# A change to a kernel

A Trainium2 kernel in Tile for eight cores. Each change is traced through the code before it is run; then its result is given, and at the end why.

## The inputs

From the reference program:

~~~python
D_MODEL = 1024
BATCH = 1
SEQ = 512
DEPTH = 1
CHUNK = 64
N_LEFT_CHUNKS = 8
BAND = (N_LEFT_CHUNKS + 1) * CHUNK
HEAD_DIM = 64
N_HEADS_A = 8
N_HEADS_B = 8
WIDTH_A = N_HEADS_A * HEAD_DIM
WIDTH_B = N_HEADS_B * HEAD_DIM
POOL_WINDOWS = (2, 4, 8, 16)
N_POOL_GROUPS = len(POOL_WINDOWS)
POOL_GROUP_DIM = D_MODEL // 8
WIDTH_C = N_POOL_GROUPS * POOL_GROUP_DIM
N_BRANCHES = 3
MAX_REL_DIST = 2 * CHUNK
REL_TABLE = MAX_REL_DIST + CHUNK
D_FF = 2816
CONV_WIDTH = 3
Q_BLOCK = 128
EPS = 1e-6
IN_SIZES = (WIDTH_A, WIDTH_A, WIDTH_A, WIDTH_B, WIDTH_B, WIDTH_B, WIDTH_C,
            N_BRANCHES * D_MODEL)
IN_COLS = sum(IN_SIZES)
IN_SPLITS = [int(v) for v in np.cumsum(IN_SIZES)[:-1]]
kernel_name = "hybrid_chunk_causal_gated_branches"
_drawn_inputs = setup_float32
def setup_float32(seed: int = 0) -> dict:
    key = jax.random.key(0)
    ks = jax.random.split(key, 20)
    f32 = jnp.float32
    n = lambda k, shape, s: jax.random.normal(k, shape, f32) * s
    L = DEPTH
    return {
        "x": n(ks[0], (BATCH, SEQ, D_MODEL), 1.0),
        "norm_mix": 1.0 + n(ks[1], (L, D_MODEL), 0.05),
        "w_in": n(ks[2], (L, D_MODEL, IN_COLS), D_MODEL ** -0.5),
        "b_gate": n(ks[3], (L, N_BRANCHES * D_MODEL), 0.1),
        "q_norm_a": 1.0 + n(ks[4], (L, HEAD_DIM), 0.05),
        "k_norm_a": 1.0 + n(ks[5], (L, HEAD_DIM), 0.05),
        "rel_bias_a": n(ks[6], (L, N_HEADS_A, REL_TABLE), 0.5),
        "w_pool": n(ks[7], (L, N_POOL_GROUPS, POOL_GROUP_DIM, POOL_GROUP_DIM), POOL_GROUP_DIM ** -0.5),
        "pool_scale": 1.0 + n(ks[8], (L, WIDTH_C), 0.1),
        "w_branch_a": n(ks[9], (L, WIDTH_A, D_MODEL), WIDTH_A ** -0.5),
        "w_branch_b": n(ks[10], (L, WIDTH_B, D_MODEL), WIDTH_B ** -0.5),
        "w_branch_c": n(ks[11], (L, WIDTH_C, D_MODEL), WIDTH_C ** -0.5),
        "w_out": n(ks[12], (L, D_MODEL, D_MODEL), D_MODEL ** -0.5),
        "norm_ffn": 1.0 + n(ks[13], (L, D_MODEL), 0.05),
        "w_up": n(ks[14], (L, D_MODEL, 2 * D_FF), D_MODEL ** -0.5),
        "conv_w": n(ks[15], (L, CONV_WIDTH, 2 * D_FF), CONV_WIDTH ** -0.5),
        "conv_b": n(ks[16], (L, 2 * D_FF), 0.02),
        "w_down": n(ks[17], (L, D_FF, D_MODEL), D_FF ** -0.5),
    }
def setup_float32(seed=0):
    import zlib
    import numpy as np
    out = dict(_drawn_inputs(seed))
    spreads = {}
    factors = {'q_norm_a': 8.0, 'k_norm_a': 8.0, 'conv_b': 4.229}
    for name, (base, spread) in spreads.items():
        noise = np.random.default_rng([zlib.crc32(name.encode()), seed]).standard_normal(out[name].shape)
        drawn = base * np.exp(spread * noise) if base else spread * noise
        out[name] = __import__('jax').numpy.asarray(drawn.astype(out[name].dtype))
    for name, factor in factors.items():
        out[name] = (out[name] * factor).astype(out[name].dtype)
    return out
def setup_inputs():
    return {k: jnp.asarray(v).astype(jnp.bfloat16) for k, v in setup_float32(0).items()}
~~~

## The kernel

This version passes the check below.

~~~python
import ml_dtypes
import numpy as np
import concourse.bass as bass
from concourse import mybir
AF = mybir.ActivationFunctionType
ALU = mybir.AluOpType
AX = mybir.AxisListType
BF = mybir.dt.bfloat16
FH = mybir.dt.float16
F32 = mybir.dt.float32
ALL = ("core_a", "core_b", "hbm")
G = [list(range(8))]
S = 512
D = 1024
EPS = 1e-6
FT = ((0, 128), (128, 128), (256, 96))
def input_shard_spec():
    return {
        "rel_bias_a": (None, ALL, None),
        "b_gate": (None, ALL),
        "pool_scale": (None, ALL),
        "w_down": (None, None, ALL),
    }
def _consts():
    n = np.arange(128)
    eye = (n[:, None] == n[None, :]).astype(np.float32)
    anti = (n[:, None] == 127 - n[None, :]).astype(np.float32)
    tri = np.where(n[:, None] >= n[None, :], -8.0, 0.0)
    strict = np.where(n[:, None] >= n[None, :], -1e30, 0.0)
    chunk = np.where((n[:, None] < 64) & (n[None, :] >= 64), -1e30, 0.0)
    return eye.astype(ml_dtypes.bfloat16), np.concatenate([anti, tri, strict, chunk], 1).astype(ml_dtypes.bfloat16)
def _bands():
    out = np.zeros((8, 128, 384), np.float32)
    t = np.arange(128)
    for c in range(8):
        win = (2, 4, 8, 16)[c // 2]
        for blk, first in ((0, True), (1, False)):
            cnt = np.minimum(t + 1, win) if first else np.full(128, win)
            inside = (t[:, None] <= t[None, :]) & (t[:, None] > t[None, :] - win)
            out[c, :, blk * 128:(blk + 1) * 128] = inside / cnt[None, :] - np.eye(128)
        out[c, :, 256:384] = ((t[:, None] - 128) > t[None, :] - win) / win
    return out.astype(np.float16)
def kernel(tc, ins, outs):
    nc = tc.nc
    out = outs[0]
    pid = nc.partition_id()
    eye, csts = _consts()
    eye_d = nc.inline_tensor(eye, "kc_eye")
    cst_d = nc.inline_tensor(csts, "kc_consts")
    band_d = nc.inline_tensor(_bands(), "kc_bands")
    ET = mybir.EngineType
    def mm(o, l, r, start=True, stop=True):
        return nc.tensor.matmul(o, l, r, start=start, stop=stop)
    with tc.sbuf_pool(name="sb", bufs=1) as sb, tc.psum_pool(name="ps", bufs=4) as psp, \
            tc.tile_pool(name="dr", bufs=1, space=bass.MemoryType.DRAM) as dr, \
            tc.sbuf_pool(name="wk", bufs=2) as wk, \
            tc.manual_schedule(engines={ET.PE, ET.Activation, ET.DVE, ET.SP, ET.Pool}):
        def pg(shape, dt=F32):
            return psp.tile(shape, dt, name="bank_g", tag="g")
        def pz(shape, dt=F32):
            return psp.tile(shape, dt, name="bank_z", tag="z")
        x = ins["x"]
        w_in = ins["w_in"][0].rearrange("(t p) c -> p t c", p=128)
        nc.scalar.preload_act_table_set("natural_log_exp_and_others")
        xt = sb.tile([128, 4, D], BF, name="xt")
        rows1 = sb.tile([8, 128], BF, name="rows1")
        idb = sb.tile([128, 128], BF, name="idb")
        cst = sb.tile([128, 512], BF, name="cst")
        band = sb.tile([128, 384], FH, name="band")
        wqkv = sb.tile([128, 8, 3, 2, 64], BF, name="wqkv")
        wu = sb.tile([128, 8, 128], BF, name="wu")
        wg = sb.tile([128, 8, 384], BF, name="wg")
        erow = sb.tile([1, 512], BF, name="erow")
        rows = sb.tile([16, 128], BF, name="rows")
        ext = dr.tile([1, 512], BF, name="ext")
        hk = sb.tile([128, 384], BF, name="hk")
        wp = sb.tile([128, 64], BF, name="wp")
        crow = sb.tile([8, 352], BF, name="crow")
        xo = sb.tile([64, D], BF, name="xo")
        def ldw(xx):
            for br in range(2):
                nc.sync.dma_start(out=wqkv[:, :, xx, br, :],
                                  in_=w_in[:, :, bass.ds(pid * 64 + (br * 1536 + xx * 512), 64)])
        nc.scalar.dma_start(out=rows1[:], in_=ins["norm_mix"][0].rearrange("(t p) -> t p", p=128))
        nc.scalar.dma_start(out=idb[:], in_=eye_d[:, :])
        nc.gpsimd.dma_start(out=erow[0:1, 64:256], in_=ins["rel_bias_a"][0])
        nc.gpsimd.memset(rows[:], 0.0)
        nc.gpsimd.dma_start(out=rows[0:1, 0:64], in_=ins["q_norm_a"][:, :])
        nc.gpsimd.dma_start(out=rows[1:2, 0:64], in_=ins["k_norm_a"][:, :])
        nc.gpsimd.dma_start(out=rows[2:3, 0:64], in_=ins["pool_scale"][:, :])
        nc.gpsimd.dma_start(out=rows[3:6, :], in_=ins["b_gate"][0].rearrange("(t p) -> t p", p=128))
        nc.gpsimd.dma_start(out=rows[6:14, :], in_=ins["norm_ffn"][0].rearrange("(t p) -> t p", p=128))
        nc.gpsimd.memset(erow[0:1, 0:64], 0.0)
        nc.gpsimd.tensor_copy(erow[0:1, 256:512], erow[0:1, 255:256].broadcast_to([1, 256]))
        nc.gpsimd.dma_start(out=ext[:], in_=erow[:])
        for i in range(4):
            nc.sync.dma_start(out=xt[:, i, :], in_=x[0, 128 * i:128 * (i + 1), :])
        ldw(0)
        ldw(1)
        ldw(2)
        nc.sync.dma_start(out=cst[:], in_=cst_d[:, :])
        nc.sync.dma_start(out=wu[:], in_=w_in[:, :, bass.ds((pid // 2) * 128 + 3072, 128)])
        e0 = ext[0:1, 0:384]
        nc.sync.dma_start(out=hk[:], in_=bass.AP(tensor=e0.tensor, offset=e0.offset, ap=[[1, 128], [1, 384]]))
        for h in range(2):
            nc.sync.dma_start(out=wg[:, 4 * h:4 * h + 4], in_=w_in[:, 4 * h:4 * h + 4, bass.ds(pid * 384 + 3584, 384)])
        nc.sync.dma_start(out=band[:], in_=band_d[bass.ds(pid, 1), :, :].rearrange("o p c -> p (o c)"))
        nc.sync.dma_start(out=wp[:], in_=ins["w_pool"][0, bass.ds(pid // 2, 1), :, bass.ds((pid % 2) * 64, 64)]
                          .rearrange("o c e -> c (o e)"))
        fill = sb.tile([128, 640], BF, name="fill")
        nc.vector.memset(fill[:, 0:128], -8.0)
        nc.vector.memset(fill[:, 384:640], 1.0)
        eps = sb.tile([128, 1], F32, name="eps")
        nc.vector.memset(eps[:], EPS)
        nc.vector.memset(fill[:, 128:256], 1.0 / 64)
        nc.vector.memset(fill[:, 256:384], 1.0 / 1024)
        I = idb[:]
        J = cst[:, 0:128]
        TRI = cst[:, 128:256]
        STRICT = cst[:, 256:384]
        CHUNK = cst[:, 384:512]
        NEG8 = fill[:, 0:128]
        ON64 = fill[:, 128:256]
        ON1K = fill[:, 256:384]
        ONE = fill[:, 384:640]
        def warm(n, cols=512):
            for _ in range(n):
                wps = pg([128, 512])
                mm(wps[:, 0:cols], fill[:, 0:128], fill[:, 0:cols])
        warm(6)
        hT = sb.tile([128, 8, S], FH, name="hT")
        qps = pg([128, S])
        kps = pg([128, S])
        ss = sb.tile([128, 4], F32, name="ss")
        rs = sb.tile([128, 4], F32, name="rs")
        rhl = sb.tile([128, 2, 4], BF, name="rhl")
        rbs = sb.tile([128, S], F32, name="rbs")
        vec1 = sb.tile([128, 8], F32, name="vec1")
        tps = {}
        def stage_a(i):
            junk = wk.tile([128, D], BF, name="junk", bufs=1)
            nc.scalar.activation(junk[:], xt[:, i, :], AF.Square, scale=1.0 / 32, accum_out=ss[:, i:i + 1])
        def stage_t(i):
            tps[i] = pz([128, 8, 128], BF)
            for k in range(8):
                nc.tensor.transpose(tps[i][:, k, :], xt[:, i, 128 * k:128 * k + 128], I)
        def stage_e(i):
            nc.vector.tensor_tensor(hT[:, :, 128 * i:128 * i + 128], tps[i][:],
                                    vec1[:].unsqueeze(2).broadcast_to([128, 8, 128]), ALU.mult)
        def stage_q(i, xx, dst):
            sl = slice(128 * i, 128 * i + 128)
            for k in range(8):
                mm(dst[:, sl], wqkv[:, k, xx], hT[:, k, sl], k == 0, k == 7)
        vp1 = pg([128, 8])
        mm(vp1[:], rows1[:], idb[0:8, 0:8])
        nc.vector.tensor_copy(vec1[:], vp1[:])
        for i in range(4):
            stage_a(i)
            stage_t(i)
            stage_e(i)
        nc.scalar.activation(rs[:], ss[:], AF.Ln, bias=eps[:])
        nc.scalar.activation(rs[:], rs[:], AF.Exp, scale=-0.5)
        nc.gpsimd.tensor_copy(rhl[:, 0], rs[:])
        nc.gpsimd.tensor_tensor(rhl[:, 1], rs[:], rhl[:, 0], ALU.subtract)
        for i in range(3):
            stage_q(i, 0, qps)
            stage_q(i, 1, kps)
        rb = pg([128, S])
        for i in range(4):
            for u in range(2):
                mm(rb[:, 128 * i:128 * i + 128], rhl[:, u, i:i + 1].broadcast_to([128, 128]), I, u == 0, u == 1)
        nc.scalar.copy(rbs[:], rb[:])
        stage_q(3, 0, qps)
        stage_q(3, 1, kps)
        qsc = sb.tile([128, S], FH, name="qsc")
        ksc = sb.tile([128, S], FH, name="ksc")
        nc.vector.tensor_tensor(qsc[:], qps[:], rbs[:], ALU.mult)
        nc.vector.tensor_tensor(ksc[:], kps[:], rbs[:], ALU.mult)
        vp = pz([128, 16], BF)
        nc.tensor.transpose(vp[:], rows[:], I[0:16, 0:16])
        vec = sb.tile([128, 16], F32, name="vec")
        nc.vector.tensor_copy(vec[:], vp[:])
        gffn = vec[:, 6:14]
        nbg = sb.tile([128, 3], F32, name="nbg")
        nc.gpsimd.tensor_scalar_mul(nbg[:], vec[:, 3:6], 0.5)
        psc = sb.tile([64, 1], F32, name="psc")
        nc.gpsimd.tensor_scalar_mul(psc[:], vec[0:64, 2:3], 0.5)
        gq = sb.tile([64, 1], F32, name="gq")
        nc.gpsimd.tensor_scalar_mul(gq[:], vec[0:64, 0:1], 0.125)
        gk = vec[0:64, 1:2]
        wb = []
        for n, nm in enumerate(("w_branch_c", "w_branch_b", "w_branch_a")):
            t = sb.tile([128, 4, D], BF, name=f"wb{n}")
            src = ins[nm][0].rearrange("(t p) d -> p t d", p=128)
            for h in range(2):
                nc.sync.dma_start(out=t[:, 2 * h:2 * h + 2], in_=src[:, 2 * h:2 * h + 2])
            wb.append(t)
        wo = sb.tile([128, 8, D], BF, name="wo")
        for h in range(4):
            nc.sync.dma_start(out=wo[:, 2 * h:2 * h + 2, :],
                              in_=ins["w_out"][0, 256 * h:256 * h + 256, :].rearrange("(t p) d -> p t d", p=128))
        nc.sync.dma_start(out=xo[:], in_=x[0, bass.ds(pid * 64, 64), :])
        nc.sync.dma_start(out=crow[0:6, :],
                          in_=ins["conv_w"][0].rearrange("j (h c) -> h j c", h=2)[:, :, bass.ds(pid * 352, 352)])
        nc.sync.dma_start(out=crow[6:8, :],
                          in_=ins["conv_b"][0].rearrange("(h c) -> h c", h=2)[:, bass.ds(pid * 352, 352)])
        sq = sb.tile([64, 2, S], BF, name="sq")
        rr = sb.tile([128, S], F32, name="rr")
        qa = sb.tile([64, S], FH, name="qa")
        ka = sb.tile([64, S], FH, name="ka")
        zs, zc, sp, ws = {}, {}, {}, {}
        def W(j):
            return S - 128 * j
        def z_mm(j, last):
            mm(zs[j][:, 0:W(j)], ksc[64:128, 128 * j:128 * j + 128], qsc[64:128, 128 * j:S], True, False)
            mm(zs[j][:, 0:128], I, STRICT, False, last)
        def b_z(j):
            zs[j] = pz([128, S])
            z_mm(j, True)
        def b_min(j):
            zc[j] = wk.tile([128, S], F32, name="zc", tag="f32w", bufs=5)
            nc.vector.tensor_scalar_min(zc[j][:, 0:W(j)], zs[j][:, 0:W(j)], 320.0)
        def b_e(j):
            nc.scalar.activation(zc[j][:, 0:W(j)], zc[j][:, 0:W(j)], AF.Exp, scale=0.125)
        def b_l(j):
            nc.scalar.activation(zc[j][:, 0:W(j)], zc[j][:, 0:W(j)], AF.Ln, bias=1.0)
        def b_sp(j):
            sp[j] = sb.tile([128, S], BF, name=f"sp{j}")
            nc.vector.scalar_tensor_tensor(sp[j][:, 0:W(j)], zs[j][:, 0:W(j)], 0.125, zc[j][:, 0:W(j)],
                                           ALU.mult, ALU.max)
        def b_c(j):
            z_mm(j, False)
            mm(zs[j][:, 0:W(j)], TRI, sp[j][:, 0:W(j)], False, j == 3)
            for jj in range(j + 1, 4):
                mm(zs[j][:, 128 * (jj - j):W(j)], NEG8, sp[jj][:, 0:W(jj)], False, jj == 3)
        def b_w(j):
            ws[j] = sb.tile([128, S], BF, name=f"w{j}")
            nc.scalar.activation(ws[j][:, 0:W(j)], zs[j][:, 0:W(j)], AF.Exp, scale=0.125)
        st, pm, pts = {}, {}, {}
        def a_s(i):
            n = 128 * (i + 1)
            st[i] = pg([128, S])
            s_ = st[i]
            mm(s_[:, 0:n], qa[:, 128 * i:128 * i + 128], ka[:, 0:n], True, False)
            mm(s_[:, 128 * i:n], hk[:, 0:128], J, False, False)
            if i > 0:
                mm(s_[:, 128 * (i - 1):128 * i], hk[:, 128:256], J, False, False)
            if i > 1:
                mm(s_[:, 0:128 * (i - 1)], hk[0:1, 256:384], ONE[0:1, 0:128 * (i - 1)], False, False)
            mm(s_[:, 128 * i + 64:n], I, CHUNK[:, 64:128], False, True)
        nms, sms = {}, {}
        def a_max(i):
            nms[i] = wk.tile([128, 1], F32, name="nm", bufs=4)
            nc.vector.tensor_reduce(nms[i][:], st[i][:, 0:128 * (i + 1)], AX.X, ALU.max, negate=True)
        def a_exp(i):
            n = 128 * (i + 1)
            pm[i] = wk.tile([128, S], BF, name="p", bufs=4)
            sms[i] = wk.tile([128, 1], F32, name="sm", bufs=4)
            nc.scalar.activation(pm[i][:, 0:n], st[i][:, 0:n], AF.Exp, bias=nms[i][:], accum_out=sms[i][:])
        def a_nrm(i):
            n = 128 * (i + 1)
            nc.vector.reciprocal(sms[i][:], sms[i][:])
            nc.vector.tensor_scalar_mul(pm[i][:, 0:n], pm[i][:, 0:n], sms[i][:])
        def a_t(i):
            pt = pg([128, 4, 128], BF)
            for j in range(i + 1):
                nc.tensor.transpose(pt[:, j, :], pm[i][:, 128 * j:128 * j + 128], I)
            pts[i] = wk.tile([128, 4, 128], BF, name="pts", bufs=4)
            nc.vector.tensor_copy(pts[i][:, 0:i + 1], pt[:, 0:i + 1])
        def a_pv(i):
            for j in range(i + 1):
                mm(oap[:, 128 * i:128 * i + 128], vv[:, j, 0:64], pts[i][:, j, :], j == 0, j == i)
        gt = sb.tile([128, 3, S], BF, name="gt")
        gps = {}
        def g_mm(b, k0, k1):
            if k0 == 0:
                gps[b] = pg([128, S])
            for k in range(k0, k1):
                mm(gps[b][:], wg[:, k, 128 * b:128 * b + 128], hT[:, k, :], k == 0, k == 7)
        gsc = sb.tile([128, 3, S], FH, name="gsc")
        def g_r(b):
            nc.vector.tensor_tensor(gsc[:, b, :], gps[b][:], rbs[:], ALU.mult)
        def g_t(b):
            nc.scalar.activation(gt[:, b, :], gsc[:, b, :], AF.Tanh, scale=0.5, bias=nbg[:, b:b + 1])
        def xchg(dst, src, stream, **kw):
            with tc.collective(replica_groups=G, shared_outs=[dst], sems=1, stream=stream) as cc:
                (recv,) = cc.sems
                inc = cc.remote_dma_broadcast_einops(dst, src, remote_sem=recv, **kw)
                cc.wait_inc(recv, inc, acquire=[dst])
        vv = sb.tile([128, 4, 128], BF, name="vv")
        uu = sb.tile([128, 4, 128], BF, name="uu")
        def v_mm(ps, i, w):
            sl = slice(128 * i, 128 * i + 128)
            for k in range(8):
                mm(ps[:, i, :], hT[:, k, sl], w(k), k == 0, k == 7)
        def v_w(k):
            return wqkv[:, k, 2]
        def u_w(k):
            return wu[:, k, :]
        vps = pg([128, 4, 128])
        v_mm(vps, 0, v_w)
        v_mm(vps, 1, v_w)
        nc.scalar.activation(sq[:, 0], qsc[0:64, :], AF.Square)
        nc.scalar.activation(sq[:, 1], ksc[0:64, :], AF.Square)
        b_z(0)
        b_z(1)
        b_min(0)
        b_e(0)
        b_min(1)
        v_mm(vps, 2, v_w)
        v_mm(vps, 3, v_w)
        b_z(2)
        b_z(3)
        sps = pg([128, S])
        mm(sps[0:64, :], ON64[0:64, 0:64], sq[:, 0])
        mm(sps[64:128, :], ON64[0:64, 0:64], sq[:, 1])
        b_l(0)
        nc.scalar.activation(rr[:], sps[:], AF.Ln, bias=eps[:])
        nc.scalar.activation(rr[:], rr[:], AF.Exp, scale=-0.5)
        b_e(1)
        b_l(1)
        b_min(2)
        b_min(3)
        for i in range(4):
            nc.vector.tensor_scalar_mul(vv[:, i, :], vps[:, i, :], rs[:, i:i + 1])
        ups = pg([128, 4, 128])
        for i in range(4):
            v_mm(ups, i, u_w)
        nc.vector.scalar_tensor_tensor(qa[:], qsc[0:64, :], gq[:], rr[0:64, :], ALU.mult, ALU.mult)
        nc.vector.scalar_tensor_tensor(ka[:], ksc[0:64, :], gk, rr[64:128, :], ALU.mult, ALU.mult)
        b_e(2)
        b_l(2)
        b_e(3)
        b_l(3)
        b_sp(0)
        b_sp(1)
        for i in range(4):
            nc.scalar.activation(uu[:, i, :], ups[:, i, :], AF.Copy, scale=rs[:, i:i + 1])
        b_sp(2)
        b_sp(3)
        a_s(3)
        a_s(2)
        a_max(3)
        g_mm(0, 0, 4)
        a_exp(3)
        a_max(2)
        a_exp(2)
        b_c(3)
        b_c(2)
        a_nrm(3)
        a_nrm(2)
        b_w(3)
        b_w(2)
        g_mm(0, 4, 8)
        g_r(0)
        a_s(1)
        a_s(0)
        a_max(1)
        a_max(0)
        a_exp(1)
        a_exp(0)
        b_c(1)
        b_c(0)
        b_w(1)
        b_w(0)
        nc.scalar.preload_act_table_set("silu_and_others")
        a_nrm(1)
        a_nrm(0)
        oap = psp.tile([64, S], F32, name="oap", tag="z")
        a_t(3)
        a_t(2)
        a_t(1)
        a_t(0)
        g_mm(1, 0, 8)
        g_r(1)
        ops_ = pz([64, S])
        for j in range(4):
            mm(ops_[:, 128 * j:S], vv[:, j, 64:128], ws[j][:, 0:W(j)], j == 0, j == 3)
        oa = sb.tile([64, S], BF, name="oa")
        ob = sb.tile([64, S], BF, name="ob")
        oc = sb.tile([64, S], BF, name="oc")
        nc.vector.tensor_scalar_mul(ob[:], ops_[:], 0.5)
        def o_xchg(n, o):
            orv = sb.tile([64, 8, 64], BF, name=f"orv{n}")
            xchg(orv[:], o[:].rearrange("p (c s) -> p c s", c=8), f"o{n}", rearrange="R p S s -> S p R s")
            return orv
        ovb = o_xchg(1, ob)
        for i in range(4):
            a_pv(i)
        nc.vector.tensor_scalar_mul(oa[:], oap[:], 0.5)
        ova = o_xchg(2, oa)
        g_t(0)
        g_t(1)
        g_mm(2, 0, 8)
        g_r(2)
        g_t(2)
        gr = sb.tile([128, 8, 3, 64], BF, name="gr")
        xchg(gr[:], gt[:].rearrange("p b (c s) -> p b c s", c=8), "g", rearrange="R p b S s -> S p R b s")
        pp = pg([128, S])
        for i in range(4):
            sl = slice(128 * i, 128 * i + 128)
            mm(pp[:, sl], uu[:, i, :], band[:, 0:128] if i == 0 else band[:, 128:256], True, i == 0)
            if i:
                mm(pp[:, sl], uu[:, i - 1, :], band[:, 256:384], False, True)
        pl = sb.tile([128, S], BF, name="pl")
        nc.vector.tensor_copy(pl[:], pp[:])
        mp = pg([64, S])
        mm(mp[:], wp[:], pl[:])
        nc.vector.tensor_scalar_mul(oc[:], mp[:], psc[:])
        ovc = o_xchg(0, oc)
        gv = gr[:].rearrange("p r b s -> p (r b) s")
        parts = {}
        def okt_(n, orv):
            k_ = sb.tile([128, 8, 352], BF, name="okt", tag="late0") if n == 2 else sb.tile([128, 4, 64], BF, name=f"okt{n}")
            if n == 2:
                k_ = k_[:].rearrange("p t c -> p (t c)")[:, 0:256].rearrange("p (t c) -> p t c", t=4)
            nc.vector.tensor_copy(k_[0:64], orv[:, 0::2, :])
            nc.vector.tensor_copy(k_[64:128], orv[:, 1::2, :])
            return k_
        ys = {}
        for n, orv in ((1, ovb), (2, ova), (0, ovc)):
            k_ = okt_(n, orv)
            y = pg([128, 8, 64])
            for t in range(8):
                for j in range(4):
                    mm(y[:, t, :], wb[n][:, j, 128 * t:128 * t + 128], k_[:, j, :], j == 0, j == 3)
            ys[n] = y
        w_up = ins["w_up"][0].rearrange("(t p) c -> p t c", p=128)
        wug = sb.tile([128, 8, 352], BF, name="wug", tag="late0")
        wuv = sb.tile([128, 8, 352], BF, name="wuv")
        for h in range(2):
            hs_ = slice(4 * h, 4 * h + 4)
            nc.sync.dma_start(out=wug[:, hs_], in_=w_up[:, hs_, bass.ds(pid * 352, 352)])
            nc.sync.dma_start(out=wuv[:, hs_], in_=w_up[:, hs_, bass.ds(pid * 352 + 2816, 352)])
        wd = sb.tile([128, 3, 8, 128], BF, name="wd")
        wdv = ins["w_down"][0].rearrange("(r f) c -> f r c", f=352)
        for i, (o, n) in enumerate(FT):
            nc.sync.dma_start(out=wd[0:n, i], in_=wdv[o:o + n])
        warm(4)
        for n, b in ((1, 1), (2, 0), (0, 2)):
            m_ = sb.tile([128, 8, 64], BF, name=f"m{n}")
            nc.vector.scalar_tensor_tensor(m_[:], gv[:, 8 * b:8 * b + 8, :], 1.0, ys[n][:], ALU.add, ALU.mult)
            parts[n] = m_
            if n == 2:
                nc.vector.tensor_tensor(parts[1][:], parts[1][:], parts[2][:], ALU.add)
        mt = sb.tile([128, 8, 64], BF, name="mt")
        nc.vector.tensor_tensor(mt[:], parts[1][:], parts[0][:], ALU.add)
        x2 = pg([128, 8, 64])
        for t in range(8):
            mm(x2[:, t, :], xo[:, 128 * t:128 * t + 128], I[0:64, 0:64], True, False)
            for k in range(8):
                mm(x2[:, t, :], wo[:, k, 128 * t:128 * t + 128], mt[:, k, :], False, k == 7)
        sq2 = sb.tile([128, 8, 64], BF, name="sq2")
        nc.scalar.preload_act_table_set("natural_log_exp_and_others")
        nc.scalar.activation(sq2[:], x2[:], AF.Square)
        x2g = sb.tile([128, 8, 64], F32, name="x2g")
        nc.vector.tensor_tensor(x2g[:], x2[:], gffn.unsqueeze(2).broadcast_to([128, 8, 64]), ALU.mult)
        warm(2)
        s2 = pz([128, 64])
        for t in range(8):
            mm(s2[:], ON1K, sq2[:, t, :], t == 0, t == 7)
        r2 = sb.tile([128, 64], F32, name="r2")
        nc.scalar.activation(r2[:], s2[:], AF.Ln, bias=eps[:])
        nc.scalar.activation(r2[:], r2[:], AF.Exp, scale=-0.5)
        h2 = sb.tile([128, 8, 64], FH, name="h2")
        nc.vector.tensor_tensor(h2[:], x2g[:], r2[:].unsqueeze(1).broadcast_to([128, 8, 64]), ALU.mult)
        h2T = sb.tile([128, 8, S], FH, name="h2T")
        xchg(h2T[:].rearrange("p t (c s) -> p t c s", c=8), h2[:], "h", repeat="R p t s -> S p t R s")
        x2b = sb.tile([128, 8, 64], BF, name="x2b")
        nc.scalar.copy(x2b[:], x2[:])
        nc.scalar.preload_act_table_set("silu_and_others")
        x2r = sb.tile([128, 8, 64], BF, name="x2r")
        xchg(x2r[:], x2b[:], "x", rearrange="R p S s -> S p R s")
        cv = sb.tile([128, 3, 8], F32, name="cv")
        for i, (o, n) in enumerate(FT):
            cp = pz([128, 8], BF)
            nc.tensor.transpose(cp[0:n, :], crow[:, o:o + n], I[0:8, 0:8])
            nc.vector.tensor_copy(cv[0:n, i, :], cp[0:n, :])
        warm(9)
        dps = pz([128, 4, 128])
        us, acts, ags = {}, {}, {}
        def up(i, half, wt):
            o, n = FT[i]
            u = pg([128, S])
            for k in range(8):
                mm(u[0:n, :], wt[:, k, o:o + n], h2T[:, k, :], k == 0, k == 7)
            c_ = wk.tile([128, S], F32, name=f"c{half}", tag="f32w", bufs=5)
            b0 = 3 * half
            nc.scalar.activation(c_[0:n, :], u[0:n, :], AF.Identity, scale=cv[0:n, i, b0 + 2:b0 + 3],
                                 bias=cv[0:n, i, 6 + half:7 + half])
            nc.vector.scalar_tensor_tensor(c_[0:n, 1:S], u[0:n, 0:S - 1], cv[0:n, i, b0 + 1:b0 + 2],
                                           c_[0:n, 1:S], ALU.mult, ALU.add)
            nc.vector.scalar_tensor_tensor(c_[0:n, 2:S], u[0:n, 0:S - 2], cv[0:n, i, b0:b0 + 1],
                                           c_[0:n, 2:S], ALU.mult, ALU.add)
            return c_
        def glu(i, cg, cu):
            o, n = FT[i]
            sg = wk.tile([128, S], F32, name="sg", tag="f32w", bufs=5)
            nc.scalar.activation(sg[0:n, :], cg[0:n, :], AF.Silu)
            act = wk.tile([128, S], BF, name="act")
            nc.vector.tensor_tensor(act[0:n, :], sg[0:n, :], cu[0:n, :], ALU.mult)
            ag = sb.tile([128, 8, S], BF, name=f"ag{i}")
            xchg(ag[0:n], act[0:n, :], f"a{i}", repeat="R p s -> S p R s")
            ags[i] = ag
        def down(i):
            o, n = FT[i]
            for sblk in range(4):
                for r in range(8):
                    mm(dps[:, sblk, :], ags[i][0:n, r, 128 * sblk:128 * sblk + 128], wd[0:n, i, r, :], False,
                       i == 2 and r == 7 and sblk == 3)
        cg = up(0, 0, wug)
        cu = up(0, 1, wuv)
        glu(0, cg, cu)
        for sblk in range(4):
            mm(dps[:, sblk, :], x2r[:].rearrange("p r s -> p (r s)")[:, 128 * sblk:128 * sblk + 128], I,
               sblk == 0, False)
        cg = up(1, 0, wug)
        cu = up(1, 1, wuv)
        glu(1, cg, cu)
        cg = up(2, 0, wug)
        cu = up(2, 1, wuv)
        glu(2, cg, cu)
        down(0)
        down(1)
        warm(6)
        down(2)
        fo = sb.tile([128, 4, 128], BF, name="fo")
        nc.vector.tensor_copy(fo[:], dps[:])
        fin = sb.tile([128, 4, 8, 128], BF, name="fin")
        xchg(fin[:], fo[:], "f", repeat="R p b d -> S p b R d")
        nc.sync.dma_start(out=out[0].rearrange("(b p) d -> p b d", p=128), in_=fin[:].rearrange("p b r d -> p b (r d)"))
~~~

## The check

Each version is built for the chip and then run in the instruction-level simulator with its race detector on. The run must end, and the outputs must be finite and agree with the reference within bounds. A version can fail by a data race, a semaphore race, a deadlock, NaN or inf, wrong values, a read of memory that it has not written, or a refusal by the build. The simulator fills memory that was never written with NaN and refuses most reads of bytes that still belong to an earlier tile. Tile gives a tile its slot at its first write; tiles of one tag take their slots in the order in which the code first writes them, while other ready work may be reordered; a deadlock over slots is found when the kernel is built.

## Change 1, to the kernel above

~~~diff
--- before.py
+++ after.py
@@ -2,6 +2,7 @@
 import numpy as np
 import concourse.bass as bass
 from concourse import mybir
+from concourse.replica_groups import get_cc_xor_peer_info
 AF = mybir.ActivationFunctionType
 ALU = mybir.AluOpType
 AX = mybir.AxisListType
@@ -199,6 +200,13 @@
         for h in range(4):
             nc.sync.dma_start(out=wo[:, 2 * h:2 * h + 2, :],
                               in_=ins["w_out"][0, 256 * h:256 * h + 256, :].rearrange("(t p) d -> p t d", p=128))
+        w_up = ins["w_up"][0].rearrange("(t p) c -> p t c", p=128)
+        wug = sb.tile([128, 8, 352], BF, name="wug")
+        wuv = sb.tile([128, 8, 352], BF, name="wuv")
+        for h in range(2):
+            hs_ = slice(4 * h, 4 * h + 4)
+            nc.sync.dma_start(out=wug[:, hs_], in_=w_up[:, hs_, bass.ds(pid * 352, 352)])
+            nc.sync.dma_start(out=wuv[:, hs_], in_=w_up[:, hs_, bass.ds(pid * 352 + 2816, 352)])
         nc.sync.dma_start(out=xo[:], in_=x[0, bass.ds(pid * 64, 64), :])
         nc.sync.dma_start(out=crow[0:6, :],
                           in_=ins["conv_w"][0].rearrange("j (h c) -> h j c", h=2)[:, :, bass.ds(pid * 352, 352)])
@@ -338,15 +346,31 @@
             nc.scalar.activation(uu[:, i, :], ups[:, i, :], AF.Copy, scale=rs[:, i:i + 1])
         b_sp(2)
         b_sp(3)
+        def o_xchg(n, o):
+            orv = sb.tile([64, 8, 64], BF, name=f"orv{n}")
+            xchg(orv[:], o[:].rearrange("p (c s) -> p c s", c=8), f"o{n}", rearrange="R p S s -> S p R s")
+            return orv
         a_s(3)
         a_s(2)
         a_max(3)
+        pp = pg([128, S])
+        for i in range(4):
+            sl = slice(128 * i, 128 * i + 128)
+            mm(pp[:, sl], uu[:, i, :], band[:, 0:128] if i == 0 else band[:, 128:256], True, i == 0)
+            if i:
+                mm(pp[:, sl], uu[:, i - 1, :], band[:, 256:384], False, True)
+        pl = sb.tile([128, S], BF, name="pl")
+        nc.vector.tensor_copy(pl[:], pp[:])
         g_mm(0, 0, 4)
         a_exp(3)
         a_max(2)
         a_exp(2)
         b_c(3)
         b_c(2)
+        mp = pg([64, S])
+        mm(mp[:], wp[:], pl[:])
+        oc = sb.tile([64, S], BF, name="oc")
+        nc.vector.tensor_scalar_mul(oc[:], mp[:], psc[:])
         a_nrm(3)
         a_nrm(2)
         b_w(3)
@@ -373,126 +397,120 @@
         a_t(0)
         g_mm(1, 0, 8)
         g_r(1)
+        g_mm(2, 0, 8)
+        g_r(2)
+        ovc = o_xchg(0, oc)
+        g_t(0)
+        g_t(1)
+        g_t(2)
+        gr = sb.tile([128, 8, 3, 64], BF, name="gr")
+        xchg(gr[:], gt[:].rearrange("p b (c s) -> p b c s", c=8), "g", rearrange="R p b S s -> S p R b s")
         ops_ = pz([64, S])
         for j in range(4):
             mm(ops_[:, 128 * j:S], vv[:, j, 64:128], ws[j][:, 0:W(j)], j == 0, j == 3)
         oa = sb.tile([64, S], BF, name="oa")
         ob = sb.tile([64, S], BF, name="ob")
-        oc = sb.tile([64, S], BF, name="oc")
         nc.vector.tensor_scalar_mul(ob[:], ops_[:], 0.5)
-        def o_xchg(n, o):
-            orv = sb.tile([64, 8, 64], BF, name=f"orv{n}")
-            xchg(orv[:], o[:].rearrange("p (c s) -> p c s", c=8), f"o{n}", rearrange="R p S s -> S p R s")
-            return orv
         ovb = o_xchg(1, ob)
         for i in range(4):
             a_pv(i)
         nc.vector.tensor_scalar_mul(oa[:], oap[:], 0.5)
         ova = o_xchg(2, oa)
-        g_t(0)
-        g_t(1)
-        g_mm(2, 0, 8)
-        g_r(2)
-        g_t(2)
-        gr = sb.tile([128, 8, 3, 64], BF, name="gr")
-        xchg(gr[:], gt[:].rearrange("p b (c s) -> p b c s", c=8), "g", rearrange="R p b S s -> S p R b s")
-        pp = pg([128, S])
-        for i in range(4):
-            sl = slice(128 * i, 128 * i + 128)
-            mm(pp[:, sl], uu[:, i, :], band[:, 0:128] if i == 0 else band[:, 128:256], True, i == 0)
-            if i:
-                mm(pp[:, sl], uu[:, i - 1, :], band[:, 256:384], False, True)
-        pl = sb.tile([128, S], BF, name="pl")
-        nc.vector.tensor_copy(pl[:], pp[:])
-        mp = pg([64, S])
-        mm(mp[:], wp[:], pl[:])
-        nc.vector.tensor_scalar_mul(oc[:], mp[:], psc[:])
-        ovc = o_xchg(0, oc)
         gv = gr[:].rearrange("p r b s -> p (r b) s")
         parts = {}
         def okt_(n, orv):
-            k_ = sb.tile([128, 8, 352], BF, name="okt", tag="late0") if n == 2 else sb.tile([128, 4, 64], BF, name=f"okt{n}")
+            k_ = sb.tile([128, 3, 8, 128], BF, name="okt", tag="late0") if n == 2 else sb.tile([128, 4, 64], BF, name=f"okt{n}")
             if n == 2:
-                k_ = k_[:].rearrange("p t c -> p (t c)")[:, 0:256].rearrange("p (t c) -> p t c", t=4)
+                k_ = k_[:].rearrange("p i t c -> p (i t c)")[:, 0:256].rearrange("p (t c) -> p t c", t=4)
             nc.vector.tensor_copy(k_[0:64], orv[:, 0::2, :])
             nc.vector.tensor_copy(k_[64:128], orv[:, 1::2, :])
             return k_
         ys = {}
-        for n, orv in ((1, ovb), (2, ova), (0, ovc)):
+        for n, orv in ((0, ovc), (1, ovb), (2, ova)):
             k_ = okt_(n, orv)
             y = pg([128, 8, 64])
             for t in range(8):
                 for j in range(4):
                     mm(y[:, t, :], wb[n][:, j, 128 * t:128 * t + 128], k_[:, j, :], j == 0, j == 3)
             ys[n] = y
-        w_up = ins["w_up"][0].rearrange("(t p) c -> p t c", p=128)
-        wug = sb.tile([128, 8, 352], BF, name="wug", tag="late0")
-        wuv = sb.tile([128, 8, 352], BF, name="wuv")
-        for h in range(2):
-            hs_ = slice(4 * h, 4 * h + 4)
-            nc.sync.dma_start(out=wug[:, hs_], in_=w_up[:, hs_, bass.ds(pid * 352, 352)])
-            nc.sync.dma_start(out=wuv[:, hs_], in_=w_up[:, hs_, bass.ds(pid * 352 + 2816, 352)])
-        wd = sb.tile([128, 3, 8, 128], BF, name="wd")
+        wd = sb.tile([128, 3, 8, 128], BF, name="wd", tag="late0")
         wdv = ins["w_down"][0].rearrange("(r f) c -> f r c", f=352)
         for i, (o, n) in enumerate(FT):
             nc.sync.dma_start(out=wd[0:n, i], in_=wdv[o:o + n])
-        warm(4)
-        for n, b in ((1, 1), (2, 0), (0, 2)):
+        for n, b in ((0, 2), (1, 1), (2, 0)):
             m_ = sb.tile([128, 8, 64], BF, name=f"m{n}")
             nc.vector.scalar_tensor_tensor(m_[:], gv[:, 8 * b:8 * b + 8, :], 1.0, ys[n][:], ALU.add, ALU.mult)
             parts[n] = m_
-            if n == 2:
-                nc.vector.tensor_tensor(parts[1][:], parts[1][:], parts[2][:], ALU.add)
+            if n == 1:
+                nc.vector.tensor_tensor(parts[1][:], parts[1][:], parts[0][:], ALU.add)
         mt = sb.tile([128, 8, 64], BF, name="mt")
-        nc.vector.tensor_tensor(mt[:], parts[1][:], parts[0][:], ALU.add)
-        x2 = pg([128, 8, 64])
-        for t in range(8):
-            mm(x2[:, t, :], xo[:, 128 * t:128 * t + 128], I[0:64, 0:64], True, False)
-            for k in range(8):
-                mm(x2[:, t, :], wo[:, k, 128 * t:128 * t + 128], mt[:, k, :], False, k == 7)
+        nc.vector.tensor_tensor(mt[:], parts[1][:], parts[2][:], ALU.add)
+        x2h = [pg([128, 4, 64]) for _ in range(2)]
+        for k0 in (0, 4):
+            for h in range(2):
+                for t in range(4):
+                    c0 = 512 * h + 128 * t
+                    if k0 == 0:
+                        mm(x2h[h][:, t, :], xo[:, c0:c0 + 128], I[0:64, 0:64], t == 0, False)
+                    for k in range(k0, k0 + 4):
+                        mm(x2h[h][:, t, :], wo[:, k, c0:c0 + 128], mt[:, k, :], False, k == 7 and t == 3)
         sq2 = sb.tile([128, 8, 64], BF, name="sq2")
+        x2b = sb.tile([128, 8, 64], BF, name="x2b")
+        h2p = [sb.tile([128, 4, S], FH, name=f"h2p{h}") for h in range(2)]
         nc.scalar.preload_act_table_set("natural_log_exp_and_others")
-        nc.scalar.activation(sq2[:], x2[:], AF.Square)
-        x2g = sb.tile([128, 8, 64], F32, name="x2g")
-        nc.vector.tensor_tensor(x2g[:], x2[:], gffn.unsqueeze(2).broadcast_to([128, 8, 64]), ALU.mult)
-        warm(2)
+        for h in range(2):
+            x2g = sb.tile([128, 4, 64], FH, name=f"x2g{h}")
+            nc.vector.tensor_tensor(x2g[:], x2h[h][:], gffn[:, 4 * h:4 * h + 4].unsqueeze(2).broadcast_to([128, 4, 64]),
+                                    ALU.mult)
+            nc.scalar.activation(sq2[:, 4 * h:4 * h + 4], x2h[h][:], AF.Square)
+            xchg(h2p[h][:].rearrange("p t (c s) -> p t c s", c=8), x2g[:], f"h{h}", repeat="R p t s -> S p t R s")
         s2 = pz([128, 64])
         for t in range(8):
             mm(s2[:], ON1K, sq2[:, t, :], t == 0, t == 7)
         r2 = sb.tile([128, 64], F32, name="r2")
+        r2b = sb.tile([128, 64], FH, name="r2b")
         nc.scalar.activation(r2[:], s2[:], AF.Ln, bias=eps[:])
-        nc.scalar.activation(r2[:], r2[:], AF.Exp, scale=-0.5)
-        h2 = sb.tile([128, 8, 64], FH, name="h2")
-        nc.vector.tensor_tensor(h2[:], x2g[:], r2[:].unsqueeze(1).broadcast_to([128, 8, 64]), ALU.mult)
-        h2T = sb.tile([128, 8, S], FH, name="h2T")
-        xchg(h2T[:].rearrange("p t (c s) -> p t c s", c=8), h2[:], "h", repeat="R p t s -> S p t R s")
-        x2b = sb.tile([128, 8, 64], BF, name="x2b")
-        nc.scalar.copy(x2b[:], x2[:])
+        nc.scalar.activation(r2b[:], r2[:], AF.Exp, scale=-0.5)
+        r2a = sb.tile([128, 8, 64], FH, name="r2a")
+        xchg(r2a[:], r2b[:], "r", repeat="R p s -> S p R s")
+        for h in range(2):
+            nc.scalar.copy(x2b[:, 4 * h:4 * h + 4], x2h[h][:])
         nc.scalar.preload_act_table_set("silu_and_others")
         x2r = sb.tile([128, 8, 64], BF, name="x2r")
         xchg(x2r[:], x2b[:], "x", rearrange="R p S s -> S p R s")
+        r2v = r2a[:].rearrange("p r s -> p (r s)")
         cv = sb.tile([128, 3, 8], F32, name="cv")
         for i, (o, n) in enumerate(FT):
             cp = pz([128, 8], BF)
             nc.tensor.transpose(cp[0:n, :], crow[:, o:o + n], I[0:8, 0:8])
             nc.vector.tensor_copy(cv[0:n, i, :], cp[0:n, :])
-        warm(9)
-        dps = pz([128, 4, 128])
+        warm(13)
+        for k in range(8):
+            nc.vector.tensor_tensor(h2p[k // 4][:, k % 4, :], h2p[k // 4][:, k % 4, :], r2v, ALU.mult)
         us, acts, ags = {}, {}, {}
-        def up(i, half, wt):
+        def up(i):
             o, n = FT[i]
-            u = pg([128, S])
-            for k in range(8):
-                mm(u[0:n, :], wt[:, k, o:o + n], h2T[:, k, :], k == 0, k == 7)
-            c_ = wk.tile([128, S], F32, name=f"c{half}", tag="f32w", bufs=5)
-            b0 = 3 * half
-            nc.scalar.activation(c_[0:n, :], u[0:n, :], AF.Identity, scale=cv[0:n, i, b0 + 2:b0 + 3],
-                                 bias=cv[0:n, i, 6 + half:7 + half])
-            nc.vector.scalar_tensor_tensor(c_[0:n, 1:S], u[0:n, 0:S - 1], cv[0:n, i, b0 + 1:b0 + 2],
-                                           c_[0:n, 1:S], ALU.mult, ALU.add)
-            nc.vector.scalar_tensor_tensor(c_[0:n, 2:S], u[0:n, 0:S - 2], cv[0:n, i, b0:b0 + 1],
-                                           c_[0:n, 2:S], ALU.mult, ALU.add)
-            return c_
+            ups2 = [pg([128, S]) for _ in range(2)]
+            if i == 0:
+                for k in range(8):
+                    for half, wt in ((0, wug), (1, wuv)):
+                        mm(ups2[half][0:n, :], wt[:, k, o:o + n], h2p[k // 4][:, k % 4, :], k == 0, k == 7)
+            res = []
+            for half, wt in ((0, wug), (1, wuv)):
+                u = ups2[half]
+                if i:
+                    for k in range(8):
+                        mm(u[0:n, :], wt[:, k, o:o + n], h2p[k // 4][:, k % 4, :], k == 0, k == 7)
+                c_ = wk.tile([128, S], F32, name=f"c{half}", tag="f32w", bufs=5)
+                b0 = 3 * half
+                nc.scalar.activation(c_[0:n, :], u[0:n, :], AF.Identity, scale=cv[0:n, i, b0 + 2:b0 + 3],
+                                     bias=cv[0:n, i, 6 + half:7 + half])
+                nc.vector.scalar_tensor_tensor(c_[0:n, 1:S], u[0:n, 0:S - 1], cv[0:n, i, b0 + 1:b0 + 2],
+                                               c_[0:n, 1:S], ALU.mult, ALU.add)
+                nc.vector.scalar_tensor_tensor(c_[0:n, 2:S], u[0:n, 0:S - 2], cv[0:n, i, b0:b0 + 1],
+                                               c_[0:n, 2:S], ALU.mult, ALU.add)
+                res.append(c_)
+            return res
         def glu(i, cg, cu):
             o, n = FT[i]
             sg = wk.tile([128, S], F32, name="sg", tag="f32w", bufs=5)
@@ -502,30 +520,41 @@
             ag = sb.tile([128, 8, S], BF, name=f"ag{i}")
             xchg(ag[0:n], act[0:n, :], f"a{i}", repeat="R p s -> S p R s")
             ags[i] = ag
+        dps = [pz([128, 128]) for _ in range(4)]
+        fo = [sb.tile([128, 128], BF, name=f"fo{b}") for b in range(4)]
+        fin = [sb.tile([128, 8, 128], BF, name=f"fin{b}") for b in range(4)]
         def down(i):
             o, n = FT[i]
-            for sblk in range(4):
+            for b in range(4):
                 for r in range(8):
-                    mm(dps[:, sblk, :], ags[i][0:n, r, 128 * sblk:128 * sblk + 128], wd[0:n, i, r, :], False,
-                       i == 2 and r == 7 and sblk == 3)
-        cg = up(0, 0, wug)
-        cu = up(0, 1, wuv)
+                    mm(dps[b][:], ags[i][0:n, r, 128 * b:128 * b + 128], wd[0:n, i, r, :], False, i == 2 and r == 7)
+                if i == 2:
+                    nc.vector.tensor_copy(fo[b][:], dps[b][:])
+        cg, cu = up(0)
         glu(0, cg, cu)
-        for sblk in range(4):
-            mm(dps[:, sblk, :], x2r[:].rearrange("p r s -> p (r s)")[:, 128 * sblk:128 * sblk + 128], I,
-               sblk == 0, False)
-        cg = up(1, 0, wug)
-        cu = up(1, 1, wuv)
+        for b in range(4):
+            mm(dps[b][:], x2r[:].rearrange("p r s -> p (r s)")[:, 128 * b:128 * b + 128], I, True, False)
+        cg, cu = up(1)
         glu(1, cg, cu)
-        cg = up(2, 0, wug)
-        cu = up(2, 1, wuv)
+        cg, cu = up(2)
         glu(2, cg, cu)
         down(0)
         down(1)
-        warm(6)
         down(2)
-        fo = sb.tile([128, 4, 128], BF, name="fo")
-        nc.vector.tensor_copy(fo[:], dps[:])
-        fin = sb.tile([128, 4, 8, 128], BF, name="fin")
-        xchg(fin[:], fo[:], "f", repeat="R p b d -> S p b R d")
-        nc.sync.dma_start(out=out[0].rearrange("(b p) d -> p b d", p=128), in_=fin[:].rearrange("p b r d -> p b (r d)"))
+        with tc.collective(replica_groups=G, shared_outs=[f[:] for f in fin], sems=4, stream="f") as cc:
+            for arm in tc.SwitchCoreId([ET.Pool]):
+                chip = arm.logical - arm.logical % 8
+                rank = arm.logical % 8
+                peer = get_cc_xor_peer_info(arm.logical, rank, node_id_4=arm.node_id_4)
+                for b in range(4):
+                    cc.remote_dma(fin[b][:, rank, :], fo[b][:], remote_sem=cc.sems[b], pid=peer.peer_pid,
+                                  routing_id=peer.peer_routing_id, dma_engine_mask=peer.peer_dma_mask)
+                if rank == 0:
+                    total = 0
+                    for r in range(8):
+                        m = get_cc_xor_peer_info(chip + r, r, node_id_4=arm.node_id_4).peer_dma_mask
+                        total += bin(m).count("1")
+                    for b in range(4):
+                        cc.wait_inc(cc.sems[b], total, acquire=[fin[b][:]])
+        for b in range(4):
+            nc.sync.dma_start(out=out[0, 128 * b:128 * b + 128, :], in_=fin[b][:].rearrange("p r d -> p (r d)"))
~~~

### Trace

1. Hunks in order.
 - Import of `get_cc_xor_peer_info`.
 - `wug`, `wuv` and their DMAs move up, and `wug` leaves tag `late0`.
 - `pp`, `pl`, `mp`, `oc` move into the attention section (PSUM tag g).
 - `g_mm(2)`, `g_r(2)`, the `o0` and `g` exchanges move before `ops_`.
 - `okt` for n == 2 becomes [128,3,8,128] and shares `late0` with `wd`. Branch order becomes 0, 1, 2.
 - `x2` becomes two banks `x2h`. `x2g` is sent unnormalised as `h0`, `h1`. `r2b` is sent as `r`. `h2p` is scaled in place.
 - `up(i)` does both halves.
 - `dps`, `fo`, `fin` become four tiles each. The last exchange becomes `cc.remote_dma` inside `tc.SwitchCoreId`, with four semaphores.

2. Early `wug`/`wuv`: does another tile own those bytes? Each is now alone under its own name. `late0` is first written by `okt` (n == 2), then by the `wd` DMAs, which must await the release of `okt` after `ys[2]`. Nothing in the `ys` path depends on a later SP instruction, so this closes. Both tiles are 3·8·128·2 = 6144 bytes. The old layout had late0 5632, `wuv` 5632, `wd` 6144; the new one has the same three sizes. The `x2g` pair costs 1024 bytes against 2048, and `h2` (1024) gives way to `r2a` (1024) and `r2b` (128). SBUF falls.

3. PSUM tag g around `pp`. First writes run st3, st2, `pp`, gps0, `mp`, st1, st0. `mp` is fifth and needs one release: `a_exp(3)` frees st3, and the `pl` copy frees `pp`. Could `a_exp(3)` wait on `mp`? It needs only `a_max(3)`, which precedes the `pl` copy on DVE. PE reaches `mp` after `b_c(2)`, whose inputs `sp2`, `sp3` were written earlier on DVE. `oc` waits on `mp` and precedes `a_nrm(3)`; no PE work before `mp` needs `a_nrm`. No cycle. `uu`, `band`, `wp`, `psc` all have earlier writers under the same names.

4. The `pp` accumulation. i = 0: one start/stop matmul. i = 1: start True with stop False, then stop True. i = 3 is alike. The Trainium skill's PSUM page says a start clears the bits of the whole bank on the quadrants, not the data. Each earlier 128-column group is complete before the next start, so no sum is lost.

5. Gates. `g_t(2)` reads `gsc[:,2]`, which `g_r(2)` writes on DVE just before. The exchange `g` reads `gt` after three tanh calls. `ops_` is first written before `oap`, in zs slots whose last reads were the `b_w` calls; those are earlier on ACT. This closes without a cycle.

6. Branches. n = 0 uses b = 2, n = 1 uses b = 1, n = 2 uses b = 0, as before. `parts[1]` gains `parts[0]` at n == 1, when both exist; `mt` adds `parts[2]`. The sum is the same up to bf16 rounding.

7. `x2h`. Bank h: the `xo` matmul at t = 0 starts, clearing all four 64-column ranges' bits. At t = 1..3 the `xo` matmul with start False finds clear bits and overwrites. k 0..3 add, then on the second pass k 4..7 add; stop falls at t = 3, k = 7. Does interleaving with the other half clear anything? The other half is another slot, and PSUM tiles pad to a bank, so no. Slots: y0, y1, y2, x2h0, then x2h1 in the slot of y0, freed by the n = 0 product, which precedes `mt`. Columns `c0 = 512h + 128t` match `gffn[:, 4h:4h+4]`. This closes.

8. Delayed norm. `h2p[h]` receives x2·gffn in (t, core, s) order; `r2v` is (core, s) over 512 tokens, equal on every partition since `ON1K` fills them. The product per token equals the old `h2` with extra fp16 roundings. Values of a few units fit fp16. The eight in-place products come after both acquires and before `up(0)`. They are SBUF 16-bit operands on DVE, which is legal.

9. `up`. For i = 0 both halves interleave in two separate banks, with start at k = 0 and stop at k = 7. For i = 1 and 2 they run in sequence. Two tiles per trip rotate through four g slots; ACT and DVE free them without waiting for later PE work. Tag f32w: c0, c1, sg, c0, c1 fill five; the sixth, sg of trip 1, needs c0 of trip 0, last read by its Silu. Closed.

10. `dps`. Four z banks, first written by the `x2r` matmul with start True; the `cp` tiles are already copied. Each bank then takes 3·8 matmuls without start, stop at i = 2, r = 7, and the copy to `fo[b]` follows on DVE. Nothing later clears these bits.

11. The final gather. The arm for a core of rank r asks for the peer at xor r: r ^ r = 0, so cores 0..7 all target core 0, slot `fin[b][:, r, :]`. Rank 3 gives 3 ^ 3 = 0; rank 7 gives 0. Eight disjoint slots of 128 columns fill `fin[b]` on core 0. `total` sums the mask bits of the eight senders, fitting one increment per engine in the mask, and four separate semaphores keep the blocks apart: no wait can be met by another block's increments. The body of `remote_dma` is not printed, so its increment is taken from this count.

12. Do cores 1..7 have data in `fin`? Their arms send but neither receive nor wait, while the output DMAs run on all cores from `fin[b]`. There `fin` was never written, so those cores' `out` would hold fill values. Core 0 holds the full result in `d = 128r + column` order. Whether the check looks at the outputs of the other seven is not printed. This stays open; a NaN or unwritten-read verdict would follow if it does.

13. Weighing. Slots, bits, scaling and semaphore counts close. The riskiest new access is `in_=fin[b][:]` on the output DMA; for core 0 it is closed by `cc.wait_inc(cc.sems[b], total, acquire=[fin[b][:]])`. The gather to rank 0 is consistent throughout, with the xor peer, the slot and the lone waiter all agreeing, which fits an output taken from core 0. A pass is forecast, with the seven unwritten `fin` copies as the main danger.

Verdict before the run: it passes the check (chance of passing: 62 in 100).

### Result

The version read memory that it had not written, or went out of bounds.

~~~text
concourse.bass_interp.WorkerFailure: Worker process crashed during simulation: 2 (exit code 1), 3 (exit code 1), 4 (exit code 1), 5 (exit code 1), 6 (exit code 1), 7 (exit code 1), 8 (exit code 1)
Worker 2 raised RuntimeError: Attempt to read data for sbuf tensor fin0_964 (id: 111) accessed memory that's uninitialized
(The other workers' errors are in this exception's `raised`, and on stderr.)
~~~

## Trying a fix

Step 12 found it: `fin0_964` in Worker 2 is `fin[0]`. Workers 2 to 8 fit ranks 1 to 7, which `peer` never targets, yet every core issues the output DMA. Sending each block to all cores supplies the missing writes and keeps four semaphores and `out` valid everywhere.

~~~diff
--- before.py
+++ after.py
@@ -543,18 +543,8 @@
         down(2)
         with tc.collective(replica_groups=G, shared_outs=[f[:] for f in fin], sems=4, stream="f") as cc:
-            for arm in tc.SwitchCoreId([ET.Pool]):
-                chip = arm.logical - arm.logical % 8
-                rank = arm.logical % 8
-                peer = get_cc_xor_peer_info(arm.logical, rank, node_id_4=arm.node_id_4)
-                for b in range(4):
-                    cc.remote_dma(fin[b][:, rank, :], fo[b][:], remote_sem=cc.sems[b], pid=peer.peer_pid,
-                                  routing_id=peer.peer_routing_id, dma_engine_mask=peer.peer_dma_mask)
-                if rank == 0:
-                    total = 0
-                    for r in range(8):
-                        m = get_cc_xor_peer_info(chip + r, r, node_id_4=arm.node_id_4).peer_dma_mask
-                        total += bin(m).count("1")
-                    for b in range(4):
-                        cc.wait_inc(cc.sems[b], total, acquire=[fin[b][:]])
+            for b in range(4):
+                inc = cc.remote_dma_broadcast_einops(fin[b][:], fo[b][:], remote_sem=cc.sems[b],
+                                                     repeat="R p d -> S p R d")
+                cc.wait_inc(cc.sems[b], inc, acquire=[fin[b][:]])
         for b in range(4):
             nc.sync.dma_start(out=out[0, 128 * b:128 * b + 128, :], in_=fin[b][:].rearrange("p r d -> p (r d)"))
~~~

Each core now receives eight slots of 128 columns in every `fin[b]`, and its output DMA waits for that block's own count. The pattern is the one used for `a0`, with the count returned by the call. New is four broadcasts in one collective. The old read depended on nothing, so it may have stopped the run early and hidden a fault in the delayed norm or the moved exchanges. The traced steps on those close, so a pass is likelier. Chance of passing: 77 in 100.

The patched version passed the check.

The pass confirms the cure: every core's `fin[b]` now gets its eight slots, with four counts kept; it was not run on a chip. It gives up the gather to one core. "The old read depended on nothing" is false: no data write preceded it, but on the SP queue it followed the `wd` loads, whose tile waits for `okt`, and as a read after the join it also waited for the largest count that the arms announce, up to which the join pads the others. Whether outputs beyond core 0's are compared stays unshown.

## Why change 1 failed

The deciding rule is in the stated check: reading memory that the version has not written fails. `wait_inc` only declares a count, and the join pads the other arms up to it, but a count supplies no bytes. Before the change, `xchg(fin[:], fo[:], "f", repeat=...)` pushed every core's block to every core. On a chip the failing version would likely store leftover SBUF bytes on the other seven cores while core 0's result stays whole; not run.

The trace in hindsight. Step 12 found the fault and then let it go: "Whether the check looks at the outputs of the other seven is not printed. This stays open". That assumed an unwritten read matters only if its result is compared. The check lists "a read of memory that it has not written" as a failure in itself. The output loop over `fin[b]` sits outside both `SwitchCoreId` and `if rank == 0:`, so no schedule spares a core that receives nothing. Step 13 repeated the error by closing the access "for core 0" alone and ranking the fault as a danger below a pass.

Step 11's target of core 0 rests on an unprinted helper, though the seven failed workers fit it. The recounts of late0, `wug`, `wuv` and `wd` in step 2, of the g slots in steps 3 and 7 and of f32w in step 9 hold; the patched version keeps those lines.

To carry over. When an all-core broadcast becomes a gather to one core, check every later read of the destination on the cores that receive nothing; under this check, an output DMA that reads unwritten SBUF bytes fails even if that core's output is never compared.
